# A change to a kernel

A Trainium2 kernel in Tile. Each change is traced through the code before it is run; then its result is given, and at the end why.

## The reference

~~~python
import jax, jax.numpy as jnp
from jax import lax
import numpy as np
D_MODEL = 1024
BATCH = 1
SEQ = 512
DEPTH = 2
GRID_W = 64
CTX_LEN = 256
N_MIXERS = 2
N_POOL_GROUPS = 4
POOL_WINDOWS = (2, 4, 8, 16)
POOL_GROUP_DIM = D_MODEL // N_POOL_GROUPS
HEAD_DIM = 128
N_Q_HEADS = D_MODEL // HEAD_DIM
N_KV_HEADS = 2
Q_PER_KV = N_Q_HEADS // N_KV_HEADS
QKV_DIM = (N_Q_HEADS + 2 * N_KV_HEADS) * HEAD_DIM
ROPE_THETA = 10000.0
Q_BLOCK = 128
D_FF = 4 * D_MODEL
N_MOD = 6
EPS = 1e-6
N_POOL_LAYERS = (DEPTH + 1) // 2
N_ATTN_LAYERS = DEPTH // 2
kernel_name = 'hybrid_pool_attn_dit_block'
def rms_norm(x, g):
    xf = x.astype(jnp.float32)
    y = xf * lax.rsqrt(jnp.mean(xf * xf, axis=-1, keepdims=True) + EPS)
    return (y * g.astype(jnp.float32)).astype(x.dtype)
def ada_mods(cond, w, b):
    m = (jax.nn.silu(cond) @ w + b)[..., None, :]
    return jnp.split(m, N_MOD, axis=-1)
def modulate(h, shift, scale):
    return h * (1.0 + scale) + shift
def pool_mixer(h, w_pool, pool_scale):
    B, L, D = h.shape
    t = jnp.arange(L)
    hf = h.astype(jnp.float32)
    cs = jnp.concatenate([jnp.zeros((B, 1, D), jnp.float32), jnp.cumsum(hf, axis=1)], axis=1)
    outs = []
    for g, w in enumerate(POOL_WINDOWS):
        sl = slice(g * POOL_GROUP_DIM, (g + 1) * POOL_GROUP_DIM)
        lo = jnp.clip(t - w // 2, 0, L)
        hi = jnp.clip(t + w - w // 2, 0, L)
        csg = cs[..., sl]
        cnt = (hi - lo).astype(jnp.float32)[:, None]
        mean = (jnp.take(csg, hi, axis=1) - jnp.take(csg, lo, axis=1)) / cnt
        diff = (mean - hf[..., sl]).astype(h.dtype)
        outs.append(diff @ w_pool[g])
    return jnp.concatenate(outs, axis=-1) * pool_scale
def axial_rope_tables(L):
    rows = L // GRID_W
    row = jnp.broadcast_to(jnp.arange(rows)[:, None], (rows, GRID_W)).reshape(L).astype(jnp.float32)
    col = jnp.broadcast_to(jnp.arange(GRID_W)[None, :], (rows, GRID_W)).reshape(L).astype(jnp.float32)
    half = HEAD_DIM // 2
    inv_freq = jnp.power(jnp.float32(ROPE_THETA), -jnp.arange(0, half, 2, dtype=jnp.float32) / half)
    ang_r = row[:, None] * inv_freq
    ang_c = col[:, None] * inv_freq
    return (jnp.cos(ang_r)[:, None, :], jnp.sin(ang_r)[:, None, :],
            jnp.cos(ang_c)[:, None, :], jnp.sin(ang_c)[:, None, :])
def _rotate(x, cos, sin):
    x1, x2 = jnp.split(x, 2, axis=-1)
    return jnp.concatenate([x1 * cos - x2 * sin, x2 * cos + x1 * sin], axis=-1)
def apply_axial_rope(x, tables):
    cr, sr, cc, sc = tables
    xf = x.astype(jnp.float32)
    half = HEAD_DIM // 2
    out = jnp.concatenate([_rotate(xf[..., :half], cr, sr), _rotate(xf[..., half:], cc, sc)], axis=-1)
    return out.astype(x.dtype)
def qkv_project(h, w_qkv, g_q, g_k):
    B, L, _ = h.shape
    qkv = h @ w_qkv
    q = qkv[..., :N_Q_HEADS * HEAD_DIM].reshape(B, L, N_Q_HEADS, HEAD_DIM)
    k = qkv[..., N_Q_HEADS * HEAD_DIM:(N_Q_HEADS + N_KV_HEADS) * HEAD_DIM].reshape(B, L, N_KV_HEADS, HEAD_DIM)
    v = qkv[..., (N_Q_HEADS + N_KV_HEADS) * HEAD_DIM:].reshape(B, L, N_KV_HEADS, HEAD_DIM)
    return rms_norm(q, g_q), rms_norm(k, g_k), v
def attend(q, k, v):
    s = jnp.einsum('bqhgd,bkhd->bhgqk', q, k).astype(jnp.float32) * (HEAD_DIM ** -0.5)
    p = jax.nn.softmax(s, axis=-1).astype(v.dtype)
    return jnp.einsum('bhgqk,bkhd->bqhgd', p, v)
def attention_mixer(h_lat, h_ctx, w_qkv, g_q, g_k, w_o, need_ctx_out):
    B, L, D = h_lat.shape
    C = h_ctx.shape[1]
    tables = axial_rope_tables(L)
    q_l, k_l, v_l = qkv_project(h_lat, w_qkv, g_q, g_k)
    q_l = apply_axial_rope(q_l, tables)
    k_l = apply_axial_rope(k_l, tables)
    q_c, k_c, v_c = qkv_project(h_ctx, w_qkv, g_q, g_k)
    k_all = jnp.concatenate([k_c, k_l], axis=1)
    v_all = jnp.concatenate([v_c, v_l], axis=1)
    nb = L // Q_BLOCK
    qb = q_l.reshape(B, nb, Q_BLOCK, N_KV_HEADS, Q_PER_KV, HEAD_DIM).transpose(1, 0, 2, 3, 4, 5)
    o_blocks = lax.map(lambda qblk: attend(qblk, k_all, v_all), qb)
    o_lat = o_blocks.transpose(1, 0, 2, 3, 4, 5).reshape(B, L, D) @ w_o
    o_ctx = None
    if need_ctx_out:
        qc = q_c.reshape(B, C, N_KV_HEADS, Q_PER_KV, HEAD_DIM)
        o_ctx = attend(qc, k_c, v_c).reshape(B, C, D) @ w_o
    return o_lat, o_ctx
def sq_relu_mlp(h, w_in, w_out):
    return jnp.square(jax.nn.relu(h @ w_in)) @ w_out
def setup_inputs(seed: int = 0) -> dict:
    key = jax.random.key(seed)
    ks = jax.random.split(key, 20)
    f32 = jnp.float32
    nrm = lambda k, shape: jax.random.normal(k, shape, f32)
    gain = lambda k, shape: 1.0 + 0.05 * nrm(k, shape)
    return {
        'x': nrm(ks[0], (BATCH, SEQ, D_MODEL)),
        'c': nrm(ks[1], (BATCH, D_MODEL)),
        'ctx': nrm(ks[2], (BATCH, CTX_LEN, D_MODEL)),
        'c_ctx': nrm(ks[3], (D_MODEL,)),
        'w_ada': nrm(ks[4], (DEPTH, D_MODEL, N_MOD * D_MODEL)) * (0.5 * D_MODEL ** -0.5),
        'b_ada': 0.01 * nrm(ks[5], (DEPTH, N_MOD * D_MODEL)),
        'g_mix_pre': gain(ks[6], (DEPTH, D_MODEL)),
        'g_mix_post': gain(ks[7], (DEPTH, D_MODEL)),
        'g_mlp_pre': gain(ks[8], (DEPTH, D_MODEL)),
        'g_mlp_post': gain(ks[9], (DEPTH, D_MODEL)),
        'w_pool': nrm(ks[10], (N_POOL_LAYERS, N_POOL_GROUPS, POOL_GROUP_DIM, POOL_GROUP_DIM)) * POOL_GROUP_DIM ** -0.5,
        'pool_scale': 1.0 + 0.1 * nrm(ks[11], (N_POOL_LAYERS, D_MODEL)),
        'w_qkv': nrm(ks[12], (N_ATTN_LAYERS, D_MODEL, QKV_DIM)) * D_MODEL ** -0.5,
        'g_q': gain(ks[13], (N_ATTN_LAYERS, HEAD_DIM)),
        'g_k': gain(ks[14], (N_ATTN_LAYERS, HEAD_DIM)),
        'w_o': nrm(ks[15], (N_ATTN_LAYERS, D_MODEL, D_MODEL)) * D_MODEL ** -0.5,
        'w_mlp_in': nrm(ks[16], (DEPTH, D_MODEL, D_FF)) * D_MODEL ** -0.5,
        'w_mlp_out': nrm(ks[17], (DEPTH, D_FF, D_MODEL)) * D_FF ** -0.5,
    }
def reference(x, c, ctx, c_ctx, w_ada, b_ada, g_mix_pre, g_mix_post, g_mlp_pre, g_mlp_post,
              w_pool, pool_scale, w_qkv, g_q, g_k, w_o, w_mlp_in, w_mlp_out):
    for i in range(DEPTH):
        last = i == DEPTH - 1
        j = i // N_MIXERS
        sh1, sc1, gt1, sh2, sc2, gt2 = ada_mods(c, w_ada[i], b_ada[i])
        csh1, csc1, cgt1, csh2, csc2, cgt2 = ada_mods(c_ctx, w_ada[i], b_ada[i])
        h_lat = modulate(rms_norm(x, g_mix_pre[i]), sh1, sc1)
        h_ctx = modulate(rms_norm(ctx, g_mix_pre[i]), csh1, csc1)
        if i % N_MIXERS == 0:
            y_lat = pool_mixer(h_lat, w_pool[j], pool_scale[j])
            y_ctx = None if last else pool_mixer(h_ctx, w_pool[j], pool_scale[j])
        else:
            y_lat, y_ctx = attention_mixer(h_lat, h_ctx, w_qkv[j], g_q[j], g_k[j], w_o[j], not last)
        x = x + gt1 * rms_norm(y_lat, g_mix_post[i])
        m_lat = sq_relu_mlp(modulate(rms_norm(x, g_mlp_pre[i]), sh2, sc2), w_mlp_in[i], w_mlp_out[i])
        x = x + gt2 * rms_norm(m_lat, g_mlp_post[i])
        if not last:
            ctx = ctx + cgt1 * rms_norm(y_ctx, g_mix_post[i])
            m_ctx = sq_relu_mlp(modulate(rms_norm(ctx, g_mlp_pre[i]), csh2, csc2), w_mlp_in[i], w_mlp_out[i])
            ctx = ctx + cgt2 * rms_norm(m_ctx, g_mlp_post[i])
    return x
_drawn_inputs = setup_inputs
def setup_inputs(seed=0):
    import zlib
    import numpy as np
    out = dict(_drawn_inputs(seed))
    spreads = {}
    factors = {'g_mix_pre': 3.306, 'g_mix_post': 2.891, 'g_mlp_post': 2.846, 'g_q': 8.0, 'g_k': 8.0}
    for name, (base, spread) in spreads.items():
        noise = np.random.default_rng([zlib.crc32(name.encode()), seed]).standard_normal(out[name].shape)
        drawn = base * np.exp(spread * noise) if base else spread * noise
        out[name] = __import__('jax').numpy.asarray(drawn.astype(out[name].dtype))
    for name, factor in factors.items():
        out[name] = (out[name] * factor).astype(out[name].dtype)
    return out
~~~

## The kernel

This version passes the check below. Parts that the changes do not touch are left out, as marked.

~~~python
from contextlib import ExitStack
import numpy as np
import concourse.bass as bass
from concourse import mybir
from concourse._compat import with_exitstack
from concourse.masks import make_identity
F32 = mybir.dt.float32
F32R = mybir.dt.float32r
BF16 = mybir.dt.bfloat16
AF = mybir.ActivationFunctionType
ALU = mybir.AluOpType
AX = mybir.AxisListType
PSUM = bass.MemoryType.PSUM
P = 128
D = 1024
KT = D // P
LAT = 512
CTX = 256
TOK = LAT + CTX
NL = LAT // P
NT = TOK // P
FF = 4096
NG = FF // 256
HD = 128
NQ = 8
NKV = 2
EPS = 1e-6
HALO = 8
BW = P + 2 * HALO
SEGS = ((0, LAT), (LAT, CTX))
SH1, SC1, GT1, SH2, SC2, GT2 = range(6)
NSPLIT = 4
TC_OPTS = dict(schedule_with_timeline_sim=True)
class Steps:
    def __init__(self):
        self.items = []
    def at(self, t, fn, *args):
        self.items.append((t, len(self.items), fn, args))
    def run(self):
        for _, _, fn, args in sorted(self.items, key=lambda z: z[:2]):
            fn(*args)
@with_exitstack
def backbone(ctx: ExitStack, tc, x, c, ctx_in, c_ctx, w_ada, b_ada, g_mix_pre, g_mix_post,
# ... lines 44 to 47 left out
    const = ctx.enter_context(tc.tile_pool(name="const", bufs=1))
    small = ctx.enter_context(tc.tile_pool(name="small", bufs=8))
    rawp = ctx.enter_context(tc.tile_pool(name="rawp", bufs=3))
    tmp = ctx.enter_context(tc.tile_pool(name="tmp", bufs=3))
    psA = ctx.enter_context(tc.tile_pool(name="psA", bufs=2, space=PSUM))
    psB = ctx.enter_context(tc.tile_pool(name="psB", bufs=4, space=PSUM))
    xr = const.tile([P, NT, D], F32, name="xr")
    acc = const.tile([P, NT * D], F32, name="acc")
    gate = const.tile([P, 2, D], F32, name="gate")
    ident = const.tile([P, P], F32, name="ident")
    cols = const.tile([P, 128], F32, name="cols")
    gpc = const.tile([P, 32], F32, name="gpc")
    cond = const.tile([P, KT, 32], F32, name="cond")
    sel = const.tile([P, 32], F32, name="sel")
    mods = [const.tile([P, 48, 2], F32, name=f"mods{i}") for i in range(2)]
    avec = [[const.tile([P, KT, 2], F32, name=f"avec{i}{s}") for s in range(2)] for i in range(2)]
    nhalf = const.tile([P, 4], F32, name="nhalf")
    junk = const.tile([P, D], BF16, name="junk")
    grow = const.tile([P, 2, HD], F32, name="grow")
    ra = const.tile([P, 2 * KT * TOK], F32R, name="ra")
    rb = const.tile([P, 18432], F32R, name="rb")
    unit = [rb[:, 6144 + 4096 * i: 6144 + 4096 * (i + 1)] for i in range(3)]
    hH = ra[:, 0:KT * TOK].rearrange("p (k n) -> p k n", n=TOK)
    hL = ra[:, KT * TOK:].rearrange("p (k n) -> p k n", n=TOK)
    accv = acc.rearrange("p (t n) -> p t n", n=D)
    def raw_load(src, width):
        t = rawp.tile([P, 2048], F32, tag="raw", name="raw")
        sy.dma_start(t.rearrange("p (a b) -> p a b", b=width), src)
        return t
    def work_tile():
        return tmp.tile([P, D], F32, tag="t", name="work")
    def sm_tile(tag):
        return small.tile([P, 8], F32, tag=tag, name=tag, bufs=2 if tag == "gc" else 8)
    def split(raw, hi, lo, pin=False):
        a = sc.copy(hi, raw)
        b = ve.tensor_tensor(out=lo, in0=raw, in1=hi, op=ALU.subtract)
        if pin:
            tc.keep_in_program_order(a)
            tc.keep_in_program_order(b)
    class Ring:
        def __init__(self, slots):
            self.slots, self.n = slots, 0
        def load(self, src, width, pin=False, wait=None):
            raw = raw_load(src, width)
            s = self.slots[self.n % len(self.slots)]
            self.n += 1
            hi, lo = s[:, 0:2048], s[:, 2048:4096]
            if wait is None:
                split(raw, hi, lo, pin)
            else:
                wait.append((raw, hi, lo))
            f = lambda a: a.rearrange("p (k n) -> p k n", n=width)
            return f(hi), f(lo)
    def mean_square(src, ss):
        sc.activation(junk[:, 0:src.shape[-1]], src, AF.Square, scale=float(D) ** -0.5, accum_out=ss)
    def rstd(ss, parts):
        ms, r = sm_tile("ms"), sm_tile("rs")
        gp.tensor_scalar(out=ms[:, 0:1], in0=ss[:, 0:1], scalar1=EPS if parts == 1 else ss[:, 1:2],
                         scalar2=None if parts == 1 else EPS, op0=ALU.add,
                         op1=ALU.bypass if parts == 1 else ALU.add)
        gp.tensor_tensor(out=r[:, 0:1], in0=ms[:, 0:1], in1=nhalf[:, 0:1], op=ALU.pow)
        return r
    def row_rstd(src):
        ss = sm_tile("ss")
        mean_square(src, ss[:, 0:1])
        return rstd(ss, 1)
# ... lines 114 to 137 left out
    pp = psB.tile([P, 512], F32, tag="b", name="pp")
# ... lines 139 to 146 left out
    def ada_mm(i, m, j):
        raw = raw_load(w_ada[i, :, m * D + j * 256: m * D + (j + 1) * 256]
                       .rearrange("(k p) n -> p k n", p=P), 256).rearrange("p (k n) -> p k n", n=256)
        ps = psB.tile([P, 512], F32, tag="b", name="psada")
        for k in range(KT):
            q = 32 * (k % 4)
            te.matmul(ps[q:q + 32, 0:256], cond[:, k, :], raw[:, k, :], start=(k < 4), stop=(k >= 4))
        rows = small.tile([P, 256], F32, tag="rows", name="rows", bufs=3)
        ve.transpose(rows, ps[:, 0:256])
        rowsd[i, m, j] = ps, rows
    def ada_turn(ps, parts, nc_):
        for a in range(4):
            te.matmul(ps[32 * a:32 * a + 32, :].rearrange("p (b c) -> p c b", c=nc_), sel, parts[:, a],
                      start=True, stop=True)
    def ada_sel(i, m, j):
        ps, rows = rowsd.pop((i, m, j))
        ada_turn(ps[:, 256:260], rows.rearrange("p (b a x) -> p a x b", a=4, x=32)[:, :, 0:2, :], 2)
        ada_out(i, m, j, ps[:, 256:260], 2)
    def ada_out(i, m, j, ps, nc_):
        at = m * KT + 2 * j
        ve.tensor_tensor(out=mods[i][:, at:at + 2, 0:nc_], in0=ps.rearrange("p (b c) -> p b c", c=nc_),
                         in1=cols[:, i * 48 + at: i * 48 + at + 2].unsqueeze(2).broadcast_to([P, 2, nc_]),
                         op=ALU.add)
        if m in (SC1, SC2):
            s = 0 if m == SC1 else 1
            g0 = 96 + s * 16 + i * KT + 2 * j
            ve.scalar_tensor_tensor(out=avec[i][s][:, 2 * j:2 * j + 2, 0:nc_], in0=mods[i][:, at:at + 2, 0:nc_],
                                    scalar=1.0,
                                    in1=cols[:, g0:g0 + 2].unsqueeze(2).broadcast_to([P, 2, nc_]),
                                    op0=ALU.add, op1=ALU.mult)
    def ada_sum(i, m, j, nc_):
# ... lines 178 to 180 left out
        for c in range(nc_):
            r = small.tile([P, 256], F32, tag="rows", name="rows", bufs=3)
            z = ve.tensor_scalar(out=r, in0=raw[:, 0, :], scalar1=cond[:, 0, c:c + 1], scalar2=None, op0=ALU.mult)
            rows.append(r)
            tc.keep_in_program_order(z)
        for k in range(1, KT):
# ... lines 187 to 191 left out
        s = small.tile([P, 2, 8], F32, tag="part", name="part", bufs=2)
        ve.tensor_reduce(out=s[:, 0:nc_, :], in_=raw[:, 0:nc_, :].rearrange("p c (g q) -> p c g q", q=32),
                         axis=AX.X, op=ALU.add)
        rowsd[i, m, j] = s, nc_
    def ada_fin(i, m, j):
        part, nc_ = rowsd.pop((i, m, j))
        ps = psB.tile([P, 512], F32, tag="b", name="psada")
        ada_turn(ps[:, 0:2 * nc_], part[:, 0:nc_, :].rearrange("p c (b a) -> p a c b", a=4), nc_)
        ada_out(i, m, j, ps[:, 0:2 * nc_], nc_)
    def ada_at(st, t, i, m, j, gap=1.5):
        st.at(t, ada_mm, i, m, j)
        st.at(t + gap, ada_sel, i, m, j)
    def gate_rows(i, m, ci):
        gc = sm_tile("gc")
        g0 = (0 if m == GT1 else 16) + i * KT
        ve.tensor_tensor(out=gc, in0=mods[i][:, m * KT:(m + 1) * KT, ci], in1=gpc[:, g0:g0 + KT],
                         op=ALU.mult)
        for h in range(2):
            ps = psB.tile([P, 512], F32, tag="b", name="psg")
            for k in range(4):
                te.matmul(ps[:, k * P:(k + 1) * P], gc[:, 4 * h + k:4 * h + k + 1].broadcast_to([P, P]), ident,
                          start=True, stop=True)
            sc.copy(gate[:, ci, 512 * h:512 * h + 512], ps)
    def gated(t, dst, src, n0, n1):
        ve.tensor_tensor(out=dst[:, n0:n1], in0=src, in1=gate[:, 0 if t < NL else 1, n0:n1], op=ALU.mult)
    def residual(t, y, n0=0, n1=D):
        ve.scalar_tensor_tensor(out=xr[:, t, n0:n1], in0=y[:, n0:n1], scalar=rs[t][:, 0:1],
                                in1=xr[:, t, n0:n1], op0=ALU.mult, op1=ALU.add)
    def scaled(dst, t, r):
        ve.tensor_scalar(out=dst, in0=xr[:, t, :], scalar1=r[:, 0:1], scalar2=None, op0=ALU.mult)
    def modulated_pair(t, i, s, hi, lo, works, wide, fine):
        ci = 0 if t < NL else 1
        sh = (SH1, SH2)[s] * KT
        sl = slice(t * P, (t + 2) * P)
        pss = []
        for q in range(4):
            if not wide:
                ps = psB.tile([P, 2, 256], F32, tag="b", name="psx")
            elif q % 2 == 0:
                both = psA.tile([P, 4, 256], F32, tag="a", name="psx")
            if wide:
                ps = both[:, 2 * (q % 2):2 * (q % 2) + 2, :]
            for kk in range(2):
                k = 2 * q + kk
                for u in range(2):
# ... lines 237 to 257 left out
    def xT_psum(k):
        ps = psA.tile([P, 2, 512], F32, tag="a", name="psx")
        for t in range(NT):
            q, o = divmod(t, NL)
            te.transpose(ps[:, q, o * P:(o + 1) * P], accv[:, t, k * P:(k + 1) * P], ident)
        return ps
# ... lines 264 to 272 left out
    def mean_psum(k):
        g = k // 2
        ps = psA.tile([P, 2, 512], F32, tag="a", name="psm")
        for q, n in ((0, NL), (1, NT - NL)):
            te.matmul(ps[:, q, 0:n * P], zero[:, 0:P], zero[:, 0:n * P], start=True, stop=False)
            for i in range(n):
# ... lines 279 to 282 left out
                te.matmul(ps[:, q, lo:hi], accv[:, q * NL + i, k * P:(k + 1) * P],
                          bands[:, v, g, c0:c0 + hi - lo], start=False, stop=(i == n - 1))
        return ps
    wk, rs, mix, yg, first = {}, {}, {}, {}, []
    def rows_a(t):
        rs[t] = row_rstd(xr[:, t, :])
    def rows_b(t):
        scaled(accv[:, t, :], t, rs[t])
    def centred(k):
        pm, px = mean_psum(k), xT_psum(k)
        wm, wh = work_tile(), work_tile()
        for ci, (t0, ln) in enumerate(SEGS):
            sa = avec[0][0][:, k, ci:ci + 1]
            b = mods[0][:, SH1 * KT + k, ci:ci + 1]
            sc.activation(wm[:, t0:t0 + ln], pm[:, ci, 0:ln], AF.Identity, scale=sa, bias=b)
            if ci:
                sc.activation(wh[:, t0:t0 + ln], px[:, ci, 0:ln], AF.Identity, scale=sa, bias=b)
            else:
                ve.tensor_scalar(out=wh[:, t0:t0 + ln], in0=px[:, ci, 0:ln], scalar1=sa, scalar2=b,
                             op0=ALU.mult, op1=ALU.add)
        wm = wm[:, 0:TOK]
        ve.tensor_tensor(out=wm, in0=wm, in1=wh[:, 0:TOK], op=ALU.subtract)
        sc.copy(hH[:, k, :], wm)
        wk[k] = wm
    def centred_lo(k):
        ve.tensor_tensor(out=hL[:, k, :], in0=wk[k], in1=hH[:, k, :], op=ALU.subtract)
    wpH, wpL = rb[:, 0:2048], rb[:, 2048:4096]
    wp3H = wpH.rearrange("p (k n) -> p k n", n=256)
    wp3L = wpL.rearrange("p (k n) -> p k n", n=256)
    def pool_weights():
        wraw = raw_load(w_pool[0].rearrange("g (k p) n -> p (g k) n", p=P), 256)
        pscale = rawp.tile([P, 2048], F32, tag="raw", name="pscale")[:, 0:D]
        sy.dma_start(pscale, pool_scale[0].partition_broadcast(P))
        w4 = wraw.rearrange("p (g k n) -> p g k n", k=2, n=256)
        ve.tensor_tensor(out=w4, in0=w4, in1=pscale.rearrange("p (g n) -> p g n", n=256).unsqueeze(2)
                         .broadcast_to([P, 4, 2, 256]), op=ALU.mult)
        split(wraw, wpH, wpL)
    def pool_a(t):
        sl = slice(t * P, (t + 1) * P)
        pp_ = psA.tile([P, 2, 512], F32, tag="a", name="pspool")
        pss = [pp_[:, 0, :], pp_[:, 1, :]]
        for g in range(4):
            seq = [(a, b, k) for k in (2 * g, 2 * g + 1) for a, b in ((hH, wp3H), (hH, wp3L), (hL, wp3H))]
            for n, (a, b, k) in enumerate(seq):
                te.matmul(pss[g // 2][:, (g % 2) * 256:(g % 2 + 1) * 256], a[:, k, sl], b[:, k, :],
                          start=(n == 0), stop=(n == len(seq) - 1))
        mix[t] = pss
    def pool_ms(t):
        pss = mix[t]
        ss = sm_tile("ss")
        for q in range(2):
            mean_square(pss[q], ss[:, q:q + 1])
        rs[t] = rstd(ss, 2)
    def pool_b(t):
        for q in range(2):
            gated(t, accv[:, t, :], mix[t][q], 512 * q, 512 * q + 512)
    def norm_r(t):
        residual(t, yg.pop(t, accv[:, t, :]))
    def norm_s(t):
        rs[t] = row_rstd(xr[:, t, :])
    def norm_c(t, act=False):
        if act:
            sc.activation(accv[:, t, :], xr[:, t, :], AF.Copy, scale=rs[t][:, 0:1])
        else:
            scaled(accv[:, t, :], t, rs[t])
    def norm_pair(t, i, s, hi, lo, wide=True, fine=False):
        modulated_pair(t, i, s, hi, lo, [accv[:, t, :], accv[:, t + 1, :]], wide, fine)
    def chunks0(g):
        if g == 0:
            return [[(1, 0, 512, 256)], [(0, 0, 0, 256)], [(0, 256, 256, 256)]], [(0, 1, 512, 0), (1, 1, 256, 512)]
        return [[(0, 0, 0, 384), (1, 0, 384, 384)]], [(0, 2, 384, 0)]
    def chunks1(g):
        if g == 0:
            return [[(0, 0, 0, 256)], [(1, 0, 256, 256)]], [(0, 2, 256, 0)]
        return [[(0, 0, 0, 512)]], [(0, 1, 512, 0)]
    CHUNKS = {TOK: chunks0, LAT: chunks1}
    hids1 = [(rb[:, 4096:5120], rb[:, 5120:6144]), (rb[:, 0:1024], rb[:, 1024:2048])]
    hids0 = [(rb[:, 3072 * b:3072 * b + 1536], rb[:, 3072 * b + 1536:3072 * b + 3072]) for b in range(2)]
    class Inner:
        def __init__(self, g, w, aH, aL, hid, chunks_of, ntok):
            self.w, self.a, self.ntok = w, (aH, aL), ntok
            self.hid = [z.rearrange("p (f n) -> p f n", n=ntok) for z in hid]
            self.chunks, self.pieces = chunks_of(g)
            self.ps = {}
        def part(self, c, f):
            (wH, wL), (aH, aL) = self.w, self.a
            if f not in self.ps:
                self.ps[f] = psA.tile([P, 2, 512], F32, tag="a", name="psin")
            ps, fs = self.ps[f], slice(f * P, (f + 1) * P)
            for k in range(KT):
                for n, (w, a) in enumerate(((wH, aH), (wH, aL), (wL, aH))):
                    for bank, o, t0, ln in self.chunks[c]:
                        te.matmul(ps[:, bank, o:o + ln], w[:, k, fs], a[:, k, t0:t0 + ln],
                                  start=(k == 0 and n == 0), stop=(k == KT - 1 and n == 2))
        def square(self, f):
# ... lines 378 to 385 left out
            ve.tensor_tensor(out=lo[:, f, :], in0=q, in1=hi[:, f, :], op=ALU.subtract)
        def run(self, between=None):
            for f in range(2):
                for c in range(len(self.chunks)):
                    self.part(c, f)
                if f and between:
                    between()
                self.square(f)
    ring = Ring(unit)
    def w_in(i, g, rg, pin=False, wait=None):
        return rg.load(w_mlp_in[i, :, g * 256:(g + 1) * 256].rearrange("(k p) n -> p k n", p=P), 256, pin, wait)
    def w_out(i, g, rg, pin=False):
        return rg.load(w_mlp_out[i, g * 256:(g + 1) * 256, :].rearrange("(k p) n -> p k n", p=P), D, pin)
    st = Steps()
    for t in range(NT):
        st.at(4 + 1.5 * t, rows_a, t)
        st.at(5.6 + 1.5 * t, rows_b, t)
    A = lambda u: 17.3 + 2.92 * u
    for u in range(8):
        ada_at(st, A(u), 0, (SC1, SH1)[u % 2], u // 2)
    for k in range(KT):
        st.at(22 + 4.1 * k, centred, k)
        st.at(22 + 4.1 * k + 2.5, centred_lo, k)
    st.at(A(8), pool_weights)
    for j in range(4):
        ada_at(st, A(9 + j), 0, GT1, j)
    for u in range(8):
        ada_at(st, A(13 + u), 0, (SC2, SH2)[u % 2], u // 2)
    st.at(A(20.5), lambda: first.append(Inner(0, w_in(0, 0, ring), hH, hL, hids0[0], chunks0, TOK)))
    T = 4.4
    st.at(55.5, gate_rows, 0, GT1, 1)
    st.at(58.5, gate_rows, 0, GT1, 0)
    order = (4, 5, 0, 1, 2, 3)
    for n, t in enumerate(order):
        b = 55 + T * n
        st.at(b, pool_a, t)
        st.at(b + 0.8 * T, pool_ms, t)
        st.at(b + 0.85 * T, pool_b, t)
        st.at(b + 1.3 * T, norm_r, t)
        st.at(b + 1.9 * T, norm_s, t)
        st.at(b + 2.4 * T, norm_c, t, False)
        if t % 2:
            st.at(max(b + 2.6 * T, 78.5 + n), norm_pair, t - 1, 0, 1, hH, hL, False, n == 5)
    for c in range(2):
        for f in range(2):
            st.at(88 + 3 * c + f, lambda *a: first[0].part(*a), c, f)
    st.run()
    def mlp(i, inner, rg, hids, order, extra, mid, last, before_last):
        aH, aL = inner.a
        ntok = inner.ntok
        tiles = ntok // P
        pso = {}
        def out_mm(parts, t):
            ts_ = slice(t * P, (t + 1) * P)
            pss = [psB.tile([P, 512], F32, tag="b", name="pso") for _ in range(2)]
            seq = [(a, f, w) for (_, (hi, lo), (wH, wL)) in parts for f in range(2)
                   for a, w in ((hi, wH), (hi, wL), (lo, wH))]
            order = [(n, h) for n in range(len(seq)) for h in range(2)]
            if len(parts) > 1:
                order.sort(key=lambda z: (z[0] >= 9, z[1]))
            for n, h in order:
                a, f, w = seq[n]
                te.matmul(pss[h], a[:, f, ts_], w[:, f, 512 * h:512 * h + 512],
                          start=(n == 0), stop=(n == len(seq) - 1))
            pso[t] = pss
        def out_ev(parts, t):
            pss = pso[t]
            for h in range(2):
                d = accv[:, t, 512 * h:512 * h + 512]
                if parts[0][0] == 0:
                    ve.tensor_copy(d, pss[h])
                else:
                    ve.tensor_tensor(out=d, in0=d, in1=pss[h], op=ALU.add)
        wo_, wi = w_out(i, 0, rg, True), w_in(i, 1, rg, True)
        for f in range(2):
            if len(inner.chunks) > 1:
                inner.part(len(inner.chunks) - 1, f)
            inner.square(f)
        for g in range(NG - 1):
            if g:
                wo_, wi = w_out(i, g, rg, g < 2), w_in(i, g + 1, rg, g < 2)
            part = (g, inner.hid, wo_)
            if g == NG - 2:
                wo_ = w_out(i, NG - 1, rg)
            extra(g)
            inner = Inner(g + 1, wi, aH, aL, hids[(g + 1) % len(hids)], CHUNKS[ntok], ntok)
            inner.run((lambda: mid(g)) if g < NG - 2 else None)
            if g < NG - 2:
                for t in range(tiles):
                    out_mm([part], t)
                    out_ev([part], t)
        parts = [part, (NG - 1, inner.hid, wo_)]
        before_last()
        st = Steps()
        for n, t in enumerate(order):
            st.at(5.2 * n, out_mm, parts, t)
            st.at(5.2 * n + 5.2, out_ev, parts, t)
            last(st, n, t)
        st.run()
    dual = [(0, GT2, j, 2) for j in range(4)] + [(1, m, j, 2) for j in range(4) for m in (SC1, SH1)]
    lone = [(1, m, j, 1) for m in (GT1, SC2, SH2, GT2) for j in range(4)]
    due = {0: [], 1: []}
    def ada_step(slot, kinds):
        for u in due[slot]:
            ada_fin(*u[:3])
        due[slot] = [kinds.pop(0)] if kinds else []
        for u in due[slot]:
            ada_sum(*u)
    def mid0(g):
        ada_step(1, lone)
    def extra0(g):
        ada_step(0, dual or lone)
        if g == NG - 2:
            ada_step(1, [])
        if g == 2:
            sc.activation(junk[:, 0:1], nhalf[:, 0:1], AF.Exp)
        if g == 6:
            gate_rows(0, GT2, 0)
            gate_rows(0, GT2, 1)
    kTH = rb[:, 0:1536].rearrange("p (h n) -> p h n", n=TOK)
    kTL = rb[:, 1536:3072].rearrange("p (h n) -> p h n", n=TOK)
    vH = rb[:, 3072:4608].rearrange("p (t n) -> p t n", n=256)
    vL = rb[:, 4608:6144].rearrange("p (t n) -> p t n", n=256)
    q32 = acc[:, 0:NL * D].rearrange("p (t n) -> p t n", n=D)
    tabs = acc[:, 4 * D:6 * D].rearrange("p (w s t n) -> p w s t n", w=2, s=2, t=NL)
    swap = lambda a, o: a.rearrange("p (h o d) -> p h o d", o=2, d=32)[:, :, o, :]
    def rope_tables():
        ropes = rope.rearrange("s (t p) n -> p s t n", p=P)
        for w in range(2):
            for s in range(2):
                sy.dma_start(tabs[:, w, s], ropes[:, s])
        for w in (1, 0):
            g = grow[:, w, :]
            ve.tensor_tensor(out=tabs[:, w, 0], in0=tabs[:, w, 0],
                             in1=g.unsqueeze(1).broadcast_to([P, NL, HD]), op=ALU.mult)
            for o in range(2):
                d = tabs[:, w, 1].rearrange("p t (h o d) -> p t h o d", o=2, d=32)[:, :, :, o, :]
                ve.tensor_tensor(out=d, in0=d, in1=swap(g, 1 - o).unsqueeze(1).broadcast_to([P, NL, 2, 32]),
                                 op=ALU.mult)
    b3 = lambda a: a.rearrange("p (h d) -> p h d", d=HD)
    def project(t, ws):
        ps = psB.tile([P, 512], F32, tag="b", name="psq")
        sl = slice(t * P, (t + 1) * P)
        for k in range(KT):
            wH, wL = ws[k // 4]
            for n, (a, w) in enumerate(((hH, wH), (hH, wL), (hL, wH))):
                te.matmul(ps, a[:, k, sl], w[:, k % 4, :], start=(k == 0 and n == 0),
                          stop=(k == KT - 1 and n == 2))
        return ps
    def head_rstd(ps, nh):
        ss, ms, r = sm_tile("ss"), sm_tile("ms"), sm_tile("rs")
        for h in range(nh):
            sc.activation(junk[:, 0:HD], ps[:, h * HD:(h + 1) * HD], AF.Square, accum_out=ss[:, h:h + 1])
        gp.tensor_scalar(out=ms[:, 0:nh], in0=ss[:, 0:nh], scalar1=1.0 / HD, scalar2=EPS, op0=ALU.mult, op1=ALU.add)
        gp.tensor_tensor(out=r[:, 0:nh], in0=ms[:, 0:nh], in1=nhalf[:, 0:nh], op=ALU.pow)
        return r
    def head_norm(ps, r, nh, w, t, out_):
        n = nh * HD
        kn = work_tile()
        a = kn[:, 0:n]
        ve.tensor_tensor(out=b3(a), in0=b3(ps[:, 0:n]), in1=r[:, 0:nh].unsqueeze(2).broadcast_to([P, nh, HD]),
                         op=ALU.mult)
        if t >= NL:
            ve.tensor_tensor(out=b3(out_), in0=b3(a), in1=grow[:, w, :].unsqueeze(1).broadcast_to([P, nh, HD]),
                             op=ALU.mult)
            return
        b = kn[:, 512:512 + n]
        for o in range(2):
            s4 = lambda z, q: z.rearrange("p (h e o d) -> p h e o d", e=2, o=2, d=32)[:, :, :, q, :]
            ve.tensor_tensor(out=s4(b, o), in0=s4(a, 1 - o),
                             in1=swap(tabs[:, w, 1, t, :], o).unsqueeze(1).broadcast_to([P, nh, 2, 32]),
                             op=ALU.mult)
        ve.tensor_tensor(out=b3(a), in0=b3(a), in1=tabs[:, w, 0, t, :].unsqueeze(1).broadcast_to([P, nh, HD]),
                         op=ALU.mult)
        ve.tensor_tensor(out=out_, in0=a, in1=b, op=ALU.add)
    chunks, qring, raw0 = {}, [], []
    def w_chunk(ch, kk, wait=None, pin=False):
        chunks.setdefault(ch, []).append(
            qring[0].load(w_qkv[0, 512 * kk:512 * kk + 512, 512 * ch:512 * ch + 512]
                      .rearrange("(k p) n -> p k n", p=P), 512, pin, wait))
    pj = {}
    def norm_a(t):
        ss = sm_tile("ss")
        for h in range(2):
            mean_square(accv[:, t, 512 * h:512 * h + 512], ss[:, h:h + 1])
        rs[t] = rstd(ss, 2)
    def norm_g(t):
        yg[t] = work_tile()
        for h in range(2):
            hs = slice(512 * h, 512 * h + 512)
            gated(t, yg[t], accv[:, t, hs], 512 * h, 512 * h + 512)
    def kv_a(t):
        pj[t] = project(t, chunks[2])
    def kv_e(t):
        ps = pj[t]
        sc.copy(vH[:, t, :], ps[:, 256:512])
        ve.tensor_tensor(out=vL[:, t, :], in0=ps[:, 256:512], in1=vH[:, t, :], op=ALU.subtract)
        pj[t] = ps, head_rstd(ps, NKV)
    def kv_b(t):
        ps, r = pj[t]
        kf = xr[:, 4, 256 * (t % 4):256 * (t % 4) + 256]
        head_norm(ps, r, NKV, 1, t, kf)
        pj[t] = kf
    def kv_c(t):
        kf = pj[t]
        pk = psB.tile([P, 512], F32, tag="b", name="pk")
        for h in range(NKV):
            te.transpose(pk[:, h * P:(h + 1) * P], kf[:, h * HD:(h + 1) * HD], ident)
        pk3 = pk[:, 0:256].rearrange("p (h n) -> p h n", n=P)
        sl = slice(t * P, (t + 1) * P)
        sc.copy(kTH[:, :, sl], pk3)
        ve.tensor_tensor(out=kTL[:, :, sl], in0=pk3, in1=kTH[:, :, sl], op=ALU.subtract)
    def q_a(ch, t):
        pj[ch, t] = project(t, chunks[ch])
    def q_e(ch, t):
        ps = pj[ch, t]
        pj[ch, t] = ps, head_rstd(ps, 4)
    def q_b(ch, t):
        ps, r = pj[ch, t]
        head_norm(ps, r, 4, 0, t, q32[:, t, 512 * ch:512 * ch + 512])
    def last0(st, n, t):
        b = 5.2 * n
        st.at(b + 5.2, norm_a, t)
        st.at(b + 5.4, norm_g, t)
        st.at(b + 8.8, norm_r, t)
        st.at(b + 10, norm_s, t)
        st.at(b + 12, norm_c, t, True)
        if n % 2:
            st.at(b + 13, norm_pair, t - 1, 1, 0, hH, hL)
        if n == 1:
            st.at(b + 13.2, rope_tables)
        b = (31.4, 36.6, 41.8, 47.0, 55, 60.2)[n]
        st.at(b, kv_a, t)
        st.at(b + 5.2, kv_e, t)
        st.at(b + 5.5, kv_b, t)
        st.at(b + 13.5, kv_c, t)
        if t < NL:
            for ch in range(2):
                c = 66 + 5.2 * (t + 4 * ch)
                st.at(c, q_a, ch, t)
                st.at(c + 5.2, q_e, ch, t)
                st.at(c + 5.5, q_b, ch, t)
        if n == 5:
            st.at(5.5, lambda: split(*raw0[0], True))
            st.at(31.3, w_chunk, 2, 1)
            st.at(52, w_chunk, 0, 0, None, True)
            st.at(61, w_chunk, 0, 1, None, True)
            st.at(61.1, w_chunk, 1, 0, None, True)
            st.at(83, w_chunk, 1, 1, None, True)
            attention(st, 102.5, 2.7)
            output(st, 102.5 + 2.7 * 36.6)
    def before0():
        qring.append(Ring([unit[0], unit[2], unit[1]]))
        w_chunk(2, 0, raw0)
    sy.dma_start(grow[:, 0, :], g_q[0].partition_broadcast(P))
    sy.dma_start(grow[:, 1, :], g_k[0].partition_broadcast(P))
    ve.tensor_scalar(out=grow[:, 0, :], in0=grow[:, 0, :], scalar1=float(HD) ** -0.5, scalar2=None, op0=ALU.mult)
    oH = ra[:, 0:4096].rearrange("p (h n) -> p h n", n=LAT)
    oL = ra[:, 4096:8192].rearrange("p (h n) -> p h n", n=LAT)
    qTs = [(z[:, 0:512], z[:, 512:1024]) for z in (unit[0][:, 0:1024], unit[0][:, 1024:2048],
                                                    unit[1][:, 3072:4096], unit[2][:, 3072:4096])]
    qbuf = lambda h: qTs[h if h < 2 else 2 + h % 2]
    pTH = unit[2][:, 0:NT * LAT].rearrange("p (s n) -> p s n", n=LAT)
    pTL = unit[1][:, 0:NT * LAT].rearrange("p (s n) -> p s n", n=LAT)
    pbuf = [xr[:, 4, 0:TOK], xr[:, 5, 0:TOK], acc[:, 4 * D:4 * D + TOK], acc[:, 5 * D:5 * D + TOK]]
    aring = Ring([ra[:, 8192:12288], unit[0], unit[1], unit[2]])
    def wo_unit(ch, kk, wait=None):
        return aring.load(w_o[0, 512 * kk:512 * kk + 512, 512 * ch:512 * ch + 512]
                          .rearrange("(k p) n -> p k n", p=P), 512, True, wait)
    steps = [(h, t) for h in range(NQ) for t in range(NL)]
    smx = {}
    def q_head(h):
        qH, qL = qbuf(h)
        pq = psB.tile([P, 512], F32, tag="b", name="pq")
        for t in range(NL):
            te.transpose(pq[:, t * P:(t + 1) * P], q32[:, t, h * HD:(h + 1) * HD], ident)
        sc.copy(qH, pq)
        ve.tensor_tensor(out=qL, in0=pq, in1=qH, op=ALU.subtract)
    def s_scores(i):
# ... lines 665 to 667 left out
        ps = psA.tile([P, 2, 512], F32, tag="a", name="pss")
# ... lines 669 to 673 left out
        v = ps[:, :, 0:384]
        sm = sm_tile("sm")
        ve.tensor_reduce(out=sm[:, 0:1], in_=v, axis=AX.XY, op=ALU.max, negate=True)
        sc.activation(pbuf[i % 4].rearrange("p (c n) -> p c n", n=384), v, AF.Exp, bias=sm[:, 0:1],
                      accum_out=sm[:, 1:2])
        smx[i] = sm
    def s_norm(i):
        sm, p = smx[i], pbuf[i % 4]
        ve.reciprocal(sm[:, 2:3], sm[:, 1:2])
        if i % NSPLIT:
            ve.tensor_scalar(out=p, in0=p, scalar1=sm[:, 2:3], scalar2=None, op0=ALU.mult)
        else:
            sc.activation(p, p, AF.Copy, scale=sm[:, 2:3])
    def s_turn(i):
        _, t = steps[i]
        sl = slice(t * P, (t + 1) * P)
        p = pbuf[i % 4]
        for b in range(2):
            ps = psB.tile([P, 3, P], F32, tag="b", name="pspt")
# ... lines 693 to 698 left out
    def s_values(i):
# ... lines 700 to 704 left out
        po = psB.tile([P, 512], F32, tag="b", name="po")
# ... lines 706 to 710 left out
        ve.tensor_tensor(out=oL[:, h, qs], in0=po[:, 0:256], in1=oH[:, h, qs], op=ALU.subtract)
    wo = {0: [], 1: []}
    h1H = ra[:, 8192:12288].rearrange("p (k n) -> p k n", n=LAT)
    h1L = unit[0].rearrange("p (k n) -> p k n", n=LAT)
    y1 = acc[:, 0:NL * D].rearrange("p (t n) -> p t n", n=D)
    ss1, ps1 = {}, {}
    early, ring1 = Ring([rb[:, 0:4096]]), Ring([ra[:, 0:4096], ra[:, 4096:8192], unit[1], unit[2]])
    def attn_mm(ch, t):
        sl = slice(t * P, (t + 1) * P)
        ps = psB.tile([P, 512], F32, tag="b", name="psy")
        for k in range(KT):
            wH, wL = wo[ch][k // 4]
            for n, (a, w) in enumerate(((oH, wH), (oH, wL), (oL, wH))):
                te.matmul(ps, a[:, k, sl], w[:, k % 4, :], start=(k == 0 and n == 0),
                          stop=(k == KT - 1 and n == 2))
        ps1[t] = ps
    def attn_ev(ch, t):
        ps = ps1[t]
        if ch == 0:
            ss1[t] = sm_tile("ss")
        gated(t, y1[:, t, :], ps, 512 * ch, 512 * ch + 512)
        mean_square(ps, ss1[t][:, ch:ch + 1])
        if ch:
            rs[t] = rstd(ss1[t], 2)
    first1 = []
    def attention(st, base, unit_t):
        at = lambda i, fn, *args: st.at(base + unit_t * i, fn, *args)
        for i, (h, t) in enumerate(steps):
            if t == 0:
                at(i - 2 + (h == 1), q_head, h)
            at(i + 0.2, s_scores, i)
            at(i + 1.3, s_norm, i)
            at(i + 3.1, s_turn, i)
            if t % 2:
                at(i + 5.2, s_values, i)
        at(7, lambda: wo[0].append(wo_unit(0, 0)))
        at(12, lambda: wo[0].append(wo_unit(0, 1)))
        raws = []
        for kk in range(2):
            at(24 + kk, lambda kk: wo[1].append(wo_unit(1, kk, raws)), kk)
        at(36.4, lambda: [split(*z) for z in raws])
        at(36.5, gate_rows, 1, GT1, 0)
    def output(st, base):
        at = lambda i, fn, *args: st.at(base + i, fn, *args)
        for n, (ch, t) in enumerate(((0, 0), (0, 1), (1, 0), (0, 2), (1, 1), (0, 3), (1, 2), (1, 3))):
            b = 5.2 * n
            at(b, attn_mm, ch, t)
            at(b + 5.2, attn_ev, ch, t)
            if ch:
                at(b + 6.5, norm_r, t)
                at(b + 7.5, norm_s, t)
                at(b + 10, norm_c, t, False)
                if t % 2:
                    at(36.3 if t == 1 else b + 11, norm_pair, t - 1, 1, 1, h1H, h1L, t == 1, t == 3)
        for f in range(2):
            at(41 + f, lambda *a: first1[0].part(*a), 0, f)
        raws = []
        at(20, lambda: first1.append(Inner(0, w_in(1, 0, early, False, raws), h1H, h1L, hids1[0], chunks1, LAT)))
        at(32, lambda: split(*raws[0]))
    def fin_b(t):
        y = yg.pop(t)
        for h in range(2):
            residual(t, y, 512 * h, 512 * h + 512)
            sy.dma_start(out[0, t * P:(t + 1) * P, 512 * h:512 * h + 512], xr[:, t, 512 * h:512 * h + 512])
    def last1(st, n, t):
        st.at(5.2 * n + 5.3, norm_a, t)
        st.at(5.2 * n + 5.4, norm_g, t)
        st.at(5.2 * n + 7.8, fin_b, t)
    mlp(0, first[0], ring, hids0, (4, 5, 0, 1, 2, 3), extra0, mid0, last0, before0)
    mlp(1, first1[0], ring1, hids1, range(NL), lambda g: gate_rows(1, GT2, 0) if g == 3 else None, lambda g: None, last1, lambda: None)
_INS = ["x", "c", "ctx", "c_ctx", "w_ada", "b_ada", "g_mix_pre", "g_mix_post", "g_mlp_pre", "g_mlp_post",
        "w_pool", "pool_scale", "w_qkv", "g_q", "g_k", "w_o", "w_mlp_in", "w_mlp_out"]
def _rope_tables():
    half = HD // 2
    t = np.arange(LAT)
    inv = np.power(np.float32(10000.0), -np.arange(0, half, 2, dtype=np.float32) / np.float32(half)).astype(np.float32)
    parts = []
    for pos in (t // 64, t % 64):
        ang = pos.astype(np.float32)[:, None] * inv
        parts.append((np.cos(ang.astype(np.float64)), np.sin(ang.astype(np.float64))))
    cs = np.concatenate([parts[0][0], parts[0][0], parts[1][0], parts[1][0]], axis=1)
    sn = np.concatenate([-parts[0][1], parts[0][1], -parts[1][1], parts[1][1]], axis=1)
    return np.stack([cs, sn]).astype(np.float32)
# ... lines 794 to 808 left out
def kernel(**inputs):
# ... lines 810 to 816 left out
    args = [nc.dram_tensor(n, a.shape, mybir.dt.from_np(a.dtype), kind="ExternalInput").ap()
            for n, a in arrays.items()]
    res = nc.dram_tensor("out_0", (1, LAT, D), F32, kind="ExternalOutput").ap()
# ... lines 820 to 824 left out
~~~

## The check

Each version is built for the chip and then run in the instruction-level simulator with its race detector on. The run must end, and the outputs must be finite and agree with the reference within bounds. A version can fail by a data race, a semaphore race, a deadlock, NaN or inf, wrong values, a read of memory that it has not written, or a refusal by the build. The simulator fills memory that was never written with NaN and refuses most reads of bytes that still belong to an earlier tile. Tile gives a tile its slot at its first write; tiles of one tag take their slots in the order in which the code first writes them, while other ready work may be reordered; a deadlock over slots is found when the kernel is built. The race detector takes semaphore waits and drains, with what follows from them, as order. Queue order serves between TensorE's matmuls and transposes, except in the row-tile case below; on another engine it does not order a compute instruction's write after an earlier compute instruction's read, whatever the distance. It also counts as data races, when nothing orders them, two engines on one PSUM bank and 32-partition quadrant, reads included; two matmuls from different row tiles of one tiling mode into one bank and quadrant; and two Pool instructions in which different Q7 cores both read or both write the same 16 partitions, the cores being counted from each operand's start partition. A wait on an engine's compute instruction covers its earlier compute instructions. Most reads of SBUF or PSUM bytes last written under another tensor's name are refused, padding included.

## Change 1, to the kernel above

~~~diff
--- before.py
+++ after.py
@@ -29,7 +29,6 @@
 BW = P + 2 * HALO
 SEGS = ((0, LAT), (LAT, CTX))
 SH1, SC1, GT1, SH2, SC2, GT2 = range(6)
-NSPLIT = 4
 TC_OPTS = dict(schedule_with_timeline_sim=True)
 class Steps:
     def __init__(self):
@@ -198,9 +197,9 @@
         ps = psB.tile([P, 512], F32, tag="b", name="psada")
         ada_turn(ps[:, 0:2 * nc_], part[:, 0:nc_, :].rearrange("p c (b a) -> p a c b", a=4), nc_)
         ada_out(i, m, j, ps[:, 0:2 * nc_], nc_)
-    def ada_at(st, t, i, m, j, gap=1.5):
-        st.at(t, ada_mm, i, m, j)
-        st.at(t + gap, ada_sel, i, m, j)
+    def ada_at(st, t, i, m, j):
+        st.at(t[0], ada_mm, i, m, j)
+        st.at(t[0] + t[1], ada_sel, i, m, j)
     def gate_rows(i, m, ci):
         gc = sm_tile("gc")
         g0 = (0 if m == GT1 else 16) + i * KT
@@ -309,6 +308,7 @@
     wpH, wpL = rb[:, 0:2048], rb[:, 2048:4096]
     wp3H = wpH.rearrange("p (k n) -> p k n", n=256)
     wp3L = wpL.rearrange("p (k n) -> p k n", n=256)
+    pw = []
     def pool_weights():
         wraw = raw_load(w_pool[0].rearrange("g (k p) n -> p (g k) n", p=P), 256)
         pscale = rawp.tile([P, 2048], F32, tag="raw", name="pscale")[:, 0:D]
@@ -316,7 +316,7 @@
         w4 = wraw.rearrange("p (g k n) -> p g k n", k=2, n=256)
         ve.tensor_tensor(out=w4, in0=w4, in1=pscale.rearrange("p (g n) -> p g n", n=256).unsqueeze(2)
                          .broadcast_to([P, 4, 2, 256]), op=ALU.mult)
-        split(wraw, wpH, wpL)
+        pw.append((wraw, wpH, wpL))
     def pool_a(t):
         sl = slice(t * P, (t + 1) * P)
         pp_ = psA.tile([P, 2, 512], F32, tag="a", name="pspool")
@@ -398,37 +398,37 @@
         return rg.load(w_mlp_out[i, g * 256:(g + 1) * 256, :].rearrange("(k p) n -> p k n", p=P), D, pin)
     st = Steps()
     for t in range(NT):
-        st.at(4 + 1.5 * t, rows_a, t)
-        st.at(5.6 + 1.5 * t, rows_b, t)
-    A = lambda u: 17.3 + 2.92 * u
+        st.at([4, 5.5, 7, 8.5, 10, 11.5][t], rows_a, t)
+        st.at([5.6, 7.1, 8.6, 10.1, 11.6, 13.1][t], rows_b, t)
     for u in range(8):
-        ada_at(st, A(u), 0, (SC1, SH1)[u % 2], u // 2)
+        ada_at(st, [(17.3, 1.5), (20.22, 1.5), (23.14, 1.5), (26.06, 1.5), (28.98, 1.5), (31.9, 1.5), (34.82, 1.5), (37.74, 1.5)][u], 0, (SC1, SH1)[u % 2], u // 2)
     for k in range(KT):
-        st.at(22 + 4.1 * k, centred, k)
-        st.at(22 + 4.1 * k + 2.5, centred_lo, k)
-    st.at(A(8), pool_weights)
+        st.at([22, 26.1, 30.2, 34.3, 38.4, 42.5, 46.6, 50.7][k], centred, k)
+        st.at([24.5, 28.6, 32.7, 36.8, 40.9, 45, 49.1, 53.2][k], centred_lo, k)
+    st.at(40.66, pool_weights)
+    st.at(40.67, lambda: split(*pw[0]))
     for j in range(4):
-        ada_at(st, A(9 + j), 0, GT1, j)
+        ada_at(st, [(43.58, 1.5), (46.5, 1.5), (49.42, 1.5), (52.34, 1.5)][j], 0, GT1, j)
     for u in range(8):
-        ada_at(st, A(13 + u), 0, (SC2, SH2)[u % 2], u // 2)
-    st.at(A(20.5), lambda: first.append(Inner(0, w_in(0, 0, ring), hH, hL, hids0[0], chunks0, TOK)))
-    T = 4.4
+        ada_at(st, [(55.26, 1.5), (58.18, 1.5), (61.1, 1.5), (64.02, 1.5), (66.94, 1.5), (69.86, 1.5), (72.78, 1.5), (75.7, 1.5)][u], 0, (SC2, SH2)[u % 2], u // 2)
+    raws = []
+    st.at(77.16, lambda: first.append(Inner(0, w_in(0, 0, ring, False, raws), hH, hL, hids0[0], chunks0, TOK)))
+    st.at(77.17, lambda: split(*raws[0]))
     st.at(55.5, gate_rows, 0, GT1, 1)
     st.at(58.5, gate_rows, 0, GT1, 0)
     order = (4, 5, 0, 1, 2, 3)
     for n, t in enumerate(order):
-        b = 55 + T * n
-        st.at(b, pool_a, t)
-        st.at(b + 0.8 * T, pool_ms, t)
-        st.at(b + 0.85 * T, pool_b, t)
-        st.at(b + 1.3 * T, norm_r, t)
-        st.at(b + 1.9 * T, norm_s, t)
-        st.at(b + 2.4 * T, norm_c, t, False)
+        st.at([55, 59.4, 63.8, 68.2, 72.6, 77][n], pool_a, t)
+        st.at([58.52, 62.92, 67.32, 71.72, 76.12, 80.52][n], pool_ms, t)
+        st.at([58.74, 63.14, 67.54, 71.94, 76.34, 80.74][n], pool_b, t)
+        st.at([60.72, 65.12, 69.52, 73.92, 78.32, 82.72][n], norm_r, t)
+        st.at([63.36, 67.76, 72.16, 76.56, 80.96, 85.36][n], norm_s, t)
+        st.at([65.56, 69.96, 74.36, 78.76, 83.16, 87.56][n], norm_c, t, (False, False, False, False, False, False)[n])
         if t % 2:
-            st.at(max(b + 2.6 * T, 78.5 + n), norm_pair, t - 1, 0, 1, hH, hL, False, n == 5)
+            st.at([79.5, 81.5, 88.44][n // 2], norm_pair, t - 1, 0, 1, hH, hL, False, (False, False, True)[n // 2])
     for c in range(2):
         for f in range(2):
-            st.at(88 + 3 * c + f, lambda *a: first[0].part(*a), c, f)
+            st.at([88, 89, 91, 92][2 * c + f], lambda *a: first[0].part(*a), c, f)
     st.run()
     def mlp(i, inner, rg, hids, order, extra, mid, last, before_last):
         aH, aL = inner.a
@@ -509,11 +509,12 @@
     q32 = acc[:, 0:NL * D].rearrange("p (t n) -> p t n", n=D)
     tabs = acc[:, 4 * D:6 * D].rearrange("p (w s t n) -> p w s t n", w=2, s=2, t=NL)
     swap = lambda a, o: a.rearrange("p (h o d) -> p h o d", o=2, d=32)[:, :, o, :]
-    def rope_tables():
+    def rope_load():
         ropes = rope.rearrange("s (t p) n -> p s t n", p=P)
         for w in range(2):
             for s in range(2):
                 sy.dma_start(tabs[:, w, s], ropes[:, s])
+    def rope_tables():
         for w in (1, 0):
             g = grow[:, w, :]
             ve.tensor_tensor(out=tabs[:, w, 0], in0=tabs[:, w, 0],
@@ -604,34 +605,38 @@
         ps, r = pj[ch, t]
         head_norm(ps, r, 4, 0, t, q32[:, t, 512 * ch:512 * ch + 512])
     def last0(st, n, t):
-        b = 5.2 * n
-        st.at(b + 5.2, norm_a, t)
-        st.at(b + 5.4, norm_g, t)
-        st.at(b + 8.8, norm_r, t)
-        st.at(b + 10, norm_s, t)
-        st.at(b + 12, norm_c, t, True)
+        st.at([5.25, 10.45, 15.65, 20.85, 26.05, 31.25][n], norm_a, t)
+        st.at([5.4, 10.6, 15.8, 21, 26.2, 31.4][n], norm_g, t)
+        st.at([8.8, 14, 19.2, 24.4, 29.6, 34.8][n], norm_r, t)
+        st.at([10, 15.2, 20.4, 25.6, 30.8, 36][n], norm_s, t)
+        st.at([12, 17.2, 22.4, 27.6, 32.8, 38][n], norm_c, t, (True, True, True, True, True, True)[n])
         if n % 2:
-            st.at(b + 13, norm_pair, t - 1, 1, 0, hH, hL)
-        if n == 1:
-            st.at(b + 13.2, rope_tables)
-        b = (31.4, 36.6, 41.8, 47.0, 55, 60.2)[n]
-        st.at(b, kv_a, t)
-        st.at(b + 5.2, kv_e, t)
-        st.at(b + 5.5, kv_b, t)
-        st.at(b + 13.5, kv_c, t)
+            st.at([18.2, 28.6, 39][n // 2], norm_pair, t - 1, 1, 0, hH, hL, True, (False, False, False)[n // 2])
+        st.at([31.4, 36.6, 41.8, 47, 55, 60.2][n], kv_a, t)
+        st.at([36.6, 41.8, 47, 52.2, 60.2, 65.4][n], kv_e, t)
+        st.at([36.9, 42.1, 47.3, 52.5, 60.5, 65.7][n], kv_b, t)
+        st.at([44.9, 50.1, 55.3, 60.5, 68.5, 73.7][n], kv_c, t)
         if t < NL:
             for ch in range(2):
-                c = 66 + 5.2 * (t + 4 * ch)
-                st.at(c, q_a, ch, t)
-                st.at(c + 5.2, q_e, ch, t)
-                st.at(c + 5.5, q_b, ch, t)
+                c = t + 4 * ch
+                st.at([66, 71.2, 76.4, 81.6, 86.8, 92, 97.2, 102.4][c], q_a, ch, t)
+                st.at([71.2, 76.4, 81.6, 86.8, 92, 97.2, 102.4, 107.6][c], q_e, ch, t)
+                st.at([71.5, 76.7, 81.9, 87.1, 92.3, 97.5, 102.7, 107.9][c], q_b, ch, t)
         if n == 5:
+            st.at(18.4, rope_load)
+            st.at(18.4, rope_tables)
             st.at(5.5, lambda: split(*raw0[0], True))
-            st.at(31.3, w_chunk, 2, 1)
-            st.at(52, w_chunk, 0, 0, None, True)
-            st.at(61, w_chunk, 0, 1, None, True)
-            st.at(61.1, w_chunk, 1, 0, None, True)
-            st.at(83, w_chunk, 1, 1, None, True)
+            raws = []
+            st.at(31.3, w_chunk, 2, 1, raws)
+            st.at(31.3, lambda: split(*raws[0], False))
+            st.at(52, w_chunk, 0, 0, raws)
+            st.at(52.01, lambda: split(*raws[1], True))
+            st.at(61, w_chunk, 0, 1, raws)
+            st.at(61.01, lambda: split(*raws[2], True))
+            st.at(61.1, w_chunk, 1, 0, raws)
+            st.at(61.11, lambda: split(*raws[3], True))
+            st.at(83, w_chunk, 1, 1, raws)
+            st.at(83.01, lambda: split(*raws[4], True))
             attention(st, 102.5, 2.7)
             output(st, 102.5 + 2.7 * 36.6)
     def before0():
@@ -680,7 +685,7 @@
     def s_norm(i):
         sm, p = smx[i], pbuf[i % 4]
         ve.reciprocal(sm[:, 2:3], sm[:, 1:2])
-        if i % NSPLIT:
+        if (False,True,True,True,False,True,True,True,False,True,True,True,False,True,True,True,False,True,True,True,False,True,True,True,False,True,True,True,False,True,True,True)[i]:
             ve.tensor_scalar(out=p, in0=p, scalar1=sm[:, 2:3], scalar2=None, op0=ALU.mult)
         else:
             sc.activation(p, p, AF.Copy, scale=sm[:, 2:3])
@@ -737,7 +742,7 @@
         at = lambda i, fn, *args: st.at(base + unit_t * i, fn, *args)
         for i, (h, t) in enumerate(steps):
             if t == 0:
-                at(i - 2 + (h == 1), q_head, h)
+                at([-2, 3, 6, 10, 14, 18, 22, 26][h], q_head, h)
             at(i + 0.2, s_scores, i)
             at(i + 1.3, s_norm, i)
             at(i + 3.1, s_turn, i)
@@ -747,23 +752,24 @@
         at(12, lambda: wo[0].append(wo_unit(0, 1)))
         raws = []
         for kk in range(2):
-            at(24 + kk, lambda kk: wo[1].append(wo_unit(1, kk, raws)), kk)
-        at(36.4, lambda: [split(*z) for z in raws])
+            at((24, 25)[kk], lambda kk: wo[1].append(wo_unit(1, kk, raws)), kk)
+        at(36.4, lambda: split(*raws[0]))
+        at(36.41, lambda: split(*raws[1]))
         at(36.5, gate_rows, 1, GT1, 0)
     def output(st, base):
         at = lambda i, fn, *args: st.at(base + i, fn, *args)
         for n, (ch, t) in enumerate(((0, 0), (0, 1), (1, 0), (0, 2), (1, 1), (0, 3), (1, 2), (1, 3))):
             b = 5.2 * n
             at(b, attn_mm, ch, t)
-            at(b + 5.2, attn_ev, ch, t)
+            at([5.2, 10.4, 15.6, 20.8, 26, 31.2, 36.4, 41.6][n], attn_ev, ch, t)
             if ch:
-                at(b + 6.5, norm_r, t)
-                at(b + 7.5, norm_s, t)
-                at(b + 10, norm_c, t, False)
+                at([16.9, 27.3, 37.7, 42.9][t], norm_r, t)
+                at([17.9, 28.3, 38.7, 43.9][t], norm_s, t)
+                at([20.4, 30.8, 41.2, 46.4][t], norm_c, t, (False, False, False, False)[t])
                 if t % 2:
-                    at(36.3 if t == 1 else b + 11, norm_pair, t - 1, 1, 1, h1H, h1L, t == 1, t == 3)
+                    at(36.3 if t == 1 else 47.4, norm_pair, t - 1, 1, 1, h1H, h1L, t == 1, t == 3)
         for f in range(2):
-            at(41 + f, lambda *a: first1[0].part(*a), 0, f)
+            at((41, 42)[f], lambda *a: first1[0].part(*a), 0, f)
         raws = []
         at(20, lambda: first1.append(Inner(0, w_in(1, 0, early, False, raws), h1H, h1L, hids1[0], chunks1, LAT)))
         at(32, lambda: split(*raws[0]))
~~~

### Trace

1. Hunks in order.
 - `NSPLIT` goes. `ada_at` takes a pair `t`, touching psB tag "b" and the "rows" tag only through its unchanged callees.
 - `pool_weights` stores `(wraw, wpH, wpL)` in `pw`, and the split becomes its own step at 40.67 (rawp tag "raw", rb[0:4096]).
 - The first step list becomes literals. The first `w_in` gets a `raws` list and a separate split at 77.17 (unit[0]).
 - `rope_tables` is cut into `rope_load` (DMA into `tabs`) and the multiplies.
 - `last0` becomes literals. `norm_a` moves from b + 5.2 to b + 5.25, the rope steps are registered under n == 5, and the `w_chunk` splits become separate steps.
 - `s_norm` uses a tuple, and `q_head` times are a list.
 - The two w_o splits become two steps. `output` becomes literals.

2. Removed names. `NSPLIT` was used in `if i % NSPLIT:`, now replaced. `A` and `T` appear only in the replaced schedule. The left-out parts of `s_turn` and others cannot be inspected, and no printed line still uses the names.

3. `ada_at`. A(u) = 17.3 + 2.92u gives 17.3 at u=0, 37.74 at u=7, 43.58 at u=9, 52.34 at u=12, 55.26 at u=13 and 75.7 at u=20. The pairs hold exactly these with 1.5 beside them, and `t[0] + t[1]` gives the old select times. The lists have 8, 4 and 8 entries for loops of 8, 4 and 8. `ada_sel` still pops `rowsd` after `ada_mm` stored it.

4. Early rows and centring. 4 + 1.5t ends at 11.5, 5.6 + 1.5t at 13.1, 22 + 4.1k at 50.7, and plus 2.5 at 53.2. All of the literals agree.

5. Does a step land between `pool_weights` at 40.66 and its split at 40.67? Neighbours are `ada_sel` u=7 at 39.24 and `centred_lo` k=4 at 40.9. Nothing falls between. The traced order is therefore DMA, scale by `pscale`, `sc.copy(hi, raw)`, subtract, as before. wpH and wpL are written before `pool_a` at 55.

6. The first `w_in`. `rg.load(..., pin, wait)` receives `False, raws`, so `wait.append((raw, hi, lo))` runs and `split(*raws[0])` follows at 77.17. Is there an intruder between 77.16 and 77.17? `pool_a` n=5 is at 77 and the last `ada_sel` is at 77.2. Could `raws` be rebound before the lambda runs? The later `raws = []` lines sit inside `last0`, `attention` and `output`, so they are local. `st.run()` runs right after this list. unit[0] is written before the first `part` at 88.

7. The pool tiles, b = 55 + 4.4n. For n=0: 58.52, 58.74, 60.72, 63.36, 65.56. For n=5 (b=77): 80.52, 80.74, 82.72, 85.36, 87.56. Pairs: n=1 max(70.84, 79.5) = 79.5; n=3 max(79.64, 81.5) = 81.5; n=5 max(88.44, 83.5) = 88.44, with fine True only there. Parts: index 2c+f gives 88, 89, 91, 92. The c=0 chunk reads tokens 512..767 and c=1 reads 0..255, whose pairs were normalised at 79.5 and 81.5. Equal to the old schedule.

8. `norm_a` at b + 5.25. Formerly out_ev n, norm_a n, out_mm n+1 shared a time. Now out_mm n+1 (5.2, 10.4, ... 26) is traced before norm_a n. Does the swap disturb a tag? `out_mm` takes two psB tiles; `norm_a` takes "ss", "ms", "rs" in small and writes `junk`. They share no tag or bytes. `norm_a` reads `accv[:, t, ...]`, written by `out_ev` at 5.2n + 5.2, still earlier. `norm_g` at b + 5.4 is later, and `norm_r` at b + 8.8 finds `rs[t]`. Among the small-pool users, norm_s n=0 at 10 still precedes norm_a n=1 at 10.45, and the last norm_a (31.25) precedes the first kv_e (36.6). The order within each small tag is unchanged.

9. The rope split. Old time: n=1, b + 13.2 = 18.4. Now both steps are at 18.4, load inserted first, so `sorted(... z[:2])` keeps load before multiply. `tabs` aliases acc[4D:6D], which is accv tiles 4 and 5. Are those still needed? Their last printed use is `norm_pair(4)` at 18.2, earlier than the DMA; `modulated_pair` is partly left out, but its call precedes the write. Tile records the WAR and RAW dependences and supplies the semaphores. The first reader, `kv_b(0)` at 47.3, is later. Being registered under n == 5 alters only the insertion index, and no other step is at 18.4.

10. The `w_chunk` steps. The positional `raws` falls on `wait`. Appends run at 31.3, 52, 61, 61.1, 83, giving indices 0..4; the splits use 0..4 at 31.3 (inserted after), 52.01, 61.01, 61.11, 83.01. `split(*raws[1], True)` keeps the pin, and index 0 keeps False. No other step lies in those gaps. Slots: (2,0) unit[0], (2,1) unit[2], (0,0) unit[1], (0,1) unit[0] at 61 after the last kv_a at 60.2, (1,0) unit[2] at 61.1, (1,1) unit[1] at 83 after q_a(0,3) at 81.6. Each split is traced after the old reader and before the new one (q_a(1,0) at 86.8).

11. kv and q ties. At 36.6, kv_e n=0 is inserted before kv_a n=1; at 86.8, q_a(1,0) is inserted before q_e(0,3). Floating rounding might have ordered one otherwise in the old code. Either order holds at most two psq tiles plus one pk in four psB slots, and `pj` is keyed apart. No slot cycle follows.

12. Attention. The tuple is False at i = 0, 4, ... 28, with 32 entries, so `i % 4` is reproduced. `q_head`: h=0 gives -2, h=1 gives 3, then 6 to 26. w_o splits at 36.4 and 36.41 come after the last `s_values` (31 + 5.2 = 36.2) and before `gate_rows` at 36.5. raws[0] and raws[1] were appended at 24 and 25.

13. `output`. ev times 5.2 to 41.6; `norm_r` for ch=1, n = 2, 4, 6, 7: 16.9, 27.3, 37.7, 42.9; norm_s and norm_c match plus 7.5 and plus 10; last pair 47.4. `ps1[t]` is safe: ev(0,0) at 5.2 precedes mm(1,0) at 10.4, and ev(0,3) at 31.2 precedes mm(1,3) at 36.4. A tie decided either way leaves each pair intact.

14. Weighing. No operand, tile shape or engine changes, and the only real moves are `norm_a` past the next `out_mm` and splits detached from their loads with nothing between. The riskiest access is the rope DMA over accv tiles 4 and 5, closed by `norm_pair` at 18.2 against `st.at(18.4, rope_load)`. The Trainium skill states that DMA completion comes only through the semaphore, and Tile generates that wait. The forecast is a pass, with residual doubt for unseen lines and a scheduler shift.

Verdict before the run: it passes the check (chance of passing: 95 in 100).

### Result

The version passed the check.

## Why change 1 passed

A near version gave wrong values:

~~~text
output 0 (1, 512, 1024): relative error 6.638e-02 (under 2e-2 is asked for); farthest at (0, 62, 287): 1.9100855588912964 for 5.851465225219727
~~~

From that version to this one:

~~~diff
--- before.py
+++ after.py
@@ -606,5 +606,5 @@
         head_norm(ps, r, 4, 0, t, q32[:, t, 512 * ch:512 * ch + 512])
     def last0(st, n, t):
-        st.at([5.2, 10.4, 15.6, 20.8, 26, 31.2][n], norm_a, t)
+        st.at([5.25, 10.45, 15.65, 20.85, 26.05, 31.25][n], norm_a, t)
         st.at([5.4, 10.6, 15.8, 21, 26.2, 31.4][n], norm_g, t)
         st.at([8.8, 14, 19.2, 24.4, 29.6, 34.8][n], norm_r, t)
~~~

The easiest break is the time given to `norm_a`. `Steps.run` sorts by `z[:2]`, so the insertion index decides only between exactly equal times. `out_ev` is registered at `5.2 * n + 5.2`. In doubles, at n = 2, that is 15.600000000000001, above the literal 15.6.

In the near version `norm_a` stood at 15.6, so tile `order[2]` = 0 was traced first. Its `mean_square` read `accv` before the last `d + pss[h]`, lacking groups 14 and 15 of 16. Tile makes the later add wait for that read, so nothing races; the row scale of tile 0 is simply wrong. Recounted, the other five sums equal their literals.

The message fits: values are finite and the farthest error is at row 62, inside rows 0 to 127 of tile 0. A sum of 14 groups of 16 would raise `rstd` by about 7 %. How layer 1 turns that into 1.91 for 5.85 is not run separately.

The kernel before change 1 used `b + 5.2` with `b = 5.2 * n`, the same expression, so the tie was exact and insertion order held. Here 15.65 exceeds 15.600000000000001 by a wide margin, and `norm_a` follows `out_ev` at every n. The rule comes from the code and double arithmetic.

On a chip. No chip run of this version is shown, and a pass in the simulator leaves that open.

The trace in hindsight. Step 8 decided it: it placed `out_ev` "at 5.2n + 5.2, still earlier" than `norm_a` at b + 5.25, which recounts correctly for all six tiles. It did not see why the extra 0.05 matters: with 5.2 the literal 15.6 falls below the computed sum. Rounding was raised only in step 11, for other pairs. Step 14 named the rope DMA as the riskiest access; the near run points to `norm_a` instead.

Step 14 is false in one phrase, "the only real moves": the old `kv_e` time at n = 1, 36.6 + 5.2, is 41.800000000000004 in doubles, so `kv_a` n = 2 at 41.8 used to come first and now follows it by insertion order. Step 11 allowed for such a swap and holds either order safe. Steps 2 and 9 touch left-out lines and say so. The pass settles, for this check, step 11's doubt about slots and step 14's about a scheduler shift.

To carry over. When computed step times are replaced by literals, evaluate in doubles each pair that used to tie, such as `5.2 * n + 5.2` against a literal, and confirm that a reader still sorts after its writer.
